# Transformer layers with attention, convolution and a product-key expert feed-forward

A Trainium2 kernel in Tile, and a series of changes to it. Each change is traced through the code, then its result is given.

The kernel keeps the activations in `xT` in SBUF and multiplies them with streamed weight units, each split into a high and a low F32R half, so that `mm3` forms a product from three matmuls. Attention, convolution and expert selection are Python generators; `Merge` interleaves them with the main projections by the modelled times of `Clock`, and that fixes the order in which instructions are written. The expert phase picks 16 candidates per head. It treats the first 128 tokens row by row with gathered expert rows (`row_step`) and the other 384 densely in 16 octaves (`weighted`, `mix`). Tile derives semaphores and slot releases from the accesses, and `tc.manual_schedule()` keeps the written order.

## The inputs

The reference program's inputs, by name, type and shape:

~~~text
x: float32 [1, 512, 1024]
attn_norm_w: float32 [1, 1024]
w_in: float32 [1, 1024, 3072]
q_norm_w: float32 [1, 64]
k_norm_w: float32 [1, 64]
rel_bias: float32 [1, 8, 257]
conv_w: float32 [1, 3, 256]
out_norm_w: float32 [1, 1024]
w_out: float32 [1, 1024, 1024]
ffn_norm_w: float32 [1, 1024]
w_gate: float32 [1, 1024, 2816]
w_up: float32 [1, 1024, 2816]
w_down: float32 [1, 2816, 1024]
positions_2: int32 [1, 512]
norm1_g_2: float32 [1, 1024]
w_in_2: float32 [1, 1024, 5376]
b_in_2: float32 [1, 5376]
conv_w_2: float32 [1, 31, 1024]
conv_b_2: float32 [1, 1024]
conv_ln_g_2: float32 [1, 1024]
conv_ln_b_2: float32 [1, 1024]
w_conv_out_2: float32 [1, 1024, 1024]
attn_sinks_2: float32 [1, 16]
w_attn_o_2: float32 [1, 1024, 1024]
w_out_2: float32 [1, 1024, 1024]
norm2_g_2: float32 [1, 1024]
w_peer_q_2: float32 [1, 1024, 2048]
peer_sub_keys_2: float32 [1, 8, 2, 128, 128]
peer_u_2: float32 [1, 16384, 1024]
peer_v_2: float32 [1, 16384, 1024]
final_g_2: float32 [1024]
~~~

## The kernel

This version passes the check below. Parts that the changes do not touch are left out, as marked.

~~~python
import math
from itertools import chain
from contextlib import ExitStack
import numpy as np
import concourse.bass as bass
import concourse.tile as tile
from concourse import mybir
F32 = mybir.dt.float32
F32R = mybir.dt.float32r
BF16 = mybir.dt.bfloat16
I32 = mybir.dt.int32
U32 = mybir.dt.uint32
AF = mybir.ActivationFunctionType
ALU = mybir.AluOpType
AX = mybir.AxisListType
PSUM = bass.MemoryType.PSUM
DRAM = bass.MemoryType.DRAM
P = 128
T = 512
D = 1024
KT = 8
NB = 4
EPS = 1e-6
NEG = -1e30
NFF = 22
NOCT = 16
TBB = 5
NWARM = 12
LAT = 0.2
SEQ1 = "vg01ga23gggg"
GSP = (0, 2, 4, 8)
NPOST = 2
CVG = (1, 3, 5, 7)
PRE1 = ((0,), (3, 4, 1, 2), (6,), (5, 7))
TC = 16
TD = T - P
NTC = TD // TC
NRES = 2
VORD = list(range(NOCT - 1, NOCT - 1 - NRES, -1)) + list(range(NOCT - NRES))
PAR = {}
_n = 0
# ... lines 42 to 46 left out
NPAR = _n
U_GLU = 24 + 8 + 66
NU_BASE = U_GLU + 42 + 24 + 16
class Clock:
    def __init__(self):
        self.free = dict(PE=7.0, V=7.0, S=7.0, G=7.0)
        self.ready = {}
    @staticmethod
    def cost(kind, name, out, ins):
        n = out.free_size()
        if kind == "V":
            if name in ("tensor_reduce", "max", "max_index"):
                n = ins[-1].free_size()
            two = all(x.dtype == BF16 for x in (out, *ins))
            return 0.07 + n / (1920 if two else 960)
        if kind == "S":
            return 0.2 + n / 1400
        if kind == "G":
            return 0.95 if n <= 64 else 0.1 + n * 0.0022
        return max(n, 256) / 2400 if ins[-1].dtype != F32 else 0.03 + n / 600
    def op(self, kind, name, args, kw):
        aps = [x for x in (*args, *kw.values()) if isinstance(x, bass.AP)]
        out, ins = aps[0], aps[1:]
        get = self.at
        start = max([self.free[kind]] + [get(x) for x in ins if kind != "PE" or x is not out])
        end = start + self.cost(kind, name, out, ins or aps)
        self.free[kind] = end
        for x in [out] + ([kw["accum_out"]] if "accum_out" in kw else []):
            self.put(x, end + LAT)
    def put(self, x, when):
        lo, hi = self.span(x)
        r = self.ready.setdefault(x.tensor.name, [])
        r[:] = [e for e in r if e[0] < lo or e[1] > hi] + [(lo, hi, when)]
    @staticmethod
    def span(x):
        lo = x.offset % x.ap[0][0]
        return lo, lo + 1 + sum((n - 1) * step for step, n in x.ap[1:])
    def at(self, *aps):
        t = 0.0
        for x in aps:
            r = self.ready.get(x.tensor.name)
            if r:
                lo, hi = self.span(x)
                t = max([t] + [e[2] for e in r if e[0] < hi and e[1] > lo])
        return t
    def room(self, kind, slack, *aps):
        return lambda: max(self.free[kind] - slack, self.at(*aps) if aps else 0.0)
class Engine:
    def __init__(self, clk, kind, eng):
        self._c, self._k, self._e = clk, kind, eng
    def __getattr__(self, name):
        f = getattr(self._e, name)
        def call(*args, **kw):
            self._c.op(self._k, name, args, kw)
            return f(*args, **kw)
        return call
class Merge:
    def __init__(self, clk, **width):
        self.clk = clk
        self.width = width
        self.active = []
        self.queue = {k: [] for k in width}
    def spawn(self, lane, gen):
        self.queue[lane].append(gen)
        self.fill(lane)
    def fill(self, lane):
        while self.queue[lane] and sum(e[2] == lane for e in self.active) < self.width[lane]:
            self.active.append([self.clk.free["PE"], self.queue[lane].pop(0), lane])
    @staticmethod
    def when(e):
        return e[0]() if callable(e[0]) else e[0]
    def side(self):
        s = min(self.active, key=self.when)
        try:
            r = next(s[1])
        except StopIteration:
            self.active = [e for e in self.active if e is not s]
            self.fill(s[2])
            return
        s[0] = self.clk.free["PE"] if r is None else r
    def run(self, gen):
        out = []
        def top():
            out.append((yield from gen))
        for x in top():
            if isinstance(x, tuple):
                while any(e[2] in x for e in self.active):
                    self.side()
            elif callable(x):
                while not x():
                    self.side()
            else:
                while self.active and min(map(self.when, self.active)) <= max(self.clk.free["PE"], x):
                    self.side()
        return out[0]
def body(tc, a):
    nc = tc.nc
    clk = Clock()
    V, S, G, PE = (Engine(clk, k, e) for k, e in (("V", nc.vector), ("S", nc.scalar), ("G", nc.gpsimd),
                                                  ("PE", nc.tensor)))
    at, room = clk.at, clk.room
    with ExitStack() as ctx:
        ctx.enter_context(tc.manual_schedule())
        def mkpool(stack, name, **k):
            return stack.enter_context(tc.tile_pool(name=name, bufs=1, **k))
# ... lines 152 to 155 left out
        def slot(name, dt=F32):
            return ap.tile([P, KT, T], dt, tag="slot", name=name, bufs=2)
        dr = mkpool(ctx, "dr", space=DRAM)
        preload = lambda i: nc.scalar.preload_act_table_set(i)
        xT = cst.tile([P, KT, T], F32, name="xT")
        x_in = a["x_t"].rearrange("p (k t) -> p k t", k=KT)
        par = cst.tile([P, NPAR], F32, name="par")
        nc.scalar.dma_start(par, a["par"])
        nc.sync.dma_start(xT[:, 0], x_in[:, 0])
        def pc(name, i=0, n=1):
            c = PAR[name][0] + i
            return par[:, c:c + n]
        ones = cst.tile([P, P], F32, name="ones")
        V.memset(ones, 1.0)
        nones = cst.tile([P, P], F32, name="nones")
        V.memset(nones, -1.0)
        half = cst.tile([P, 64], F32, name="half")
        V.memset(half, -0.5)
        ident = cst.tile([P, P], F32, name="ident")
        G.affine_select(ident, ones, pattern=[[1, P]], base=0, channel_multiplier=-1,
                        compare_op=ALU.is_equal, fill=0.0)
        ntri = cst.tile([P, P], F32, name="ntri")
        G.affine_select(ntri, nones, pattern=[[-1, P]], base=0, channel_multiplier=1,
                        compare_op=ALU.is_ge, fill=0.0)
        AHEAD = 2
        NU = NU_BASE + 256
# ... lines 182 to 184 left out
        def lo_eng(i):
            return G if NU_BASE <= i < NU_BASE + 128 and not gates_on[0] else V
        def src(i):
            if i < NU_BASE:
                return a["w"], i // 2
            i -= NU_BASE
            return (a["u"], i // 2) if i < 128 else (a["v"], (i - 128) // 2)
        def feed(upto_unit):
            upto_unit = min(upto_unit, NU)
            while st["split"] < upto_unit:
                i = st["split"]
                while st["dma"] < min(i + 3, NU):
                    j = st["dma"]
                    t, n = src(j)
                    raws[j // 2] = wp.tile([P, 2, D], F32, tag="raw", name=f"raw{j}", bufs=2)
# ... lines 200 to 212 left out
                hi = wp.tile([P, D], F32R, tag="whi", name=f"w{i}h", bufs=3)
                lo = wp.tile([P, D], F32R, tag="wlo", name=f"w{i}l", bufs=3)
# ... lines 215 to 225 left out
                st["split"] += 1
        def unit(ahead=AHEAD):
            i = st["use"]
            feed(i + 1 + ahead)
            st["use"] += 1
            return parts.pop(i)
        prod_n = [0]
        cur = [None]
        def prod():
            if prod_n[0] % 8 == 0:
                cur[0] = unit()
            c = (prod_n[0] % 8) * P
            prod_n[0] += 1
            return cur[0][0][:, c:c + P], cur[0][1][:, c:c + P]
        def mm3(out, lh, ll, rh, rl, first, last):
            PE.matmul(out, lh, rl, start=first, stop=False)
            PE.matmul(out, ll, rh, start=False, stop=False)
            PE.matmul(out, lh, rh, start=False, stop=last)
# ... lines 244 to 250 left out
        NPS = 8
        def t2(name, dt=F32):
            return wk.tile([P, T], dt, tag="t2", name=name, bufs=NT2)
        def pmm(name):
            return psm.tile([P, T], F32, tag="ps", name=name, bufs=NPS)
# ... lines 256 to 260 left out
        def linear(hs, name):
            o = pmm(name)
            n = len(hs)
            for k in range(n):
                lh, ll = prod()
                yield at(lh, ll, *hs[k])
                mm3(o[:, T - hs[k][0].free_size():], lh, ll, hs[k][0], hs[k][1], k == 0, k == n - 1)
            return o
        def split(src, name, scale=None, lo_eng=V):
            h, l = t2(name + "h", F32R), t2(name + "l", F32R)
            if scale is None:
                S.activation(h, src, AF.Copy)
                lo_eng.tensor_tensor(l, src, h.bitcast(F32), ALU.subtract)
            else:
                S.activation(h, src, AF.Copy, scale=scale)
                lo_eng.scalar_tensor_tensor(l, src, scale, h.bitcast(F32), ALU.mult, ALU.subtract)
            return h, l
        def sumsq(acc, xk, k, name, E=V):
            if k == 0:
                acc = hx.tile([P, T], F32, tag="acc", name=name + "acc")
                S.activation(acc, xk, AF.Square)
            else:
                sq = t2(f"{name}sq{k}")
                S.activation(sq, xk, AF.Square)
                E.tensor_tensor(acc, acc, sq, ALU.add)
            return acc
        def rms_steps(acc, name, out):
            acc = acc if isinstance(acc, tuple) else (acc,)
            yield at(*acc)
            s_ = psd(name + "st")
            for b in range(NB):
                for e in acc:
                    PE.matmul(s_[:, b:b + 1], e[:, b * P:(b + 1) * P], ones[:, 0:1],
                              start=e is acc[0], stop=e is acc[-1])
            v = hx.tile([P, 2, NB], F32, tag="r4", name=name + "v", bufs=2)
            V.tensor_scalar(v[:, 0], s_[:, :NB], 1.0 / D, EPS, ALU.mult, ALU.add)
            G.tensor_tensor(v[:, 1], v[:, 0], half[:, :NB], ALU.pow)
            yield at(v)
            rb = psd(name + "rb")
            for b in range(NB):
                PE.transpose(rb[:, b * P:(b + 1) * P], v[:, 1, b:b + 1].to_broadcast([P, P]), ident)
            r = t2("lnr") if name == "ln" else hx.tile([P, T], F32, tag="rt", name=name + "r", bufs=1)
            S.activation(r, rb, AF.Copy)
            out[:] = [v[:, 1], r]
        def norm_in(k, wname, nxt):
            if k == 0:
                cur_n[:] = [slot(wname + "h", F32R), slot(wname + "l", F32R)]
            h, l = cur_n[0][:, k], cur_n[1][:, k]
            S.activation(h, xT[:, k, :], AF.Copy, scale=pc(wname, k))
            V.scalar_tensor_tensor(l, xT[:, k, :], pc(wname, k), h.bitcast(F32), ALU.mult, ALU.subtract)
            nxt.append((h, l))
# ... lines 312 to 317 left out
        def group_norm(*gs):
            st_ = []
            for g in gs:
# ... lines 321 to 323 left out
                s_ = wk.tile([P, 3, NB], F32, tag="gst", name=f"gst{g}", bufs=6)
# ... lines 325 to 333 left out
        def y_transpose(k):
            pt = psd(f"yT{k}")
            for b in range(NB):
                PE.transpose(pt[:, b * P:(b + 1) * P], y_tok[k][:, b, :], ident)
            ys[k] = split(pt, f"ys{k}", scale=pc("out_norm", k))
        Q = {}
# ... lines 340 to 387 left out
        def load_tb(h):
            if h < 8:
                tbs[h] = wk.tile([P, 256], F32, tag="tb", name=f"tb{h}", bufs=TBB)
                nc.sync.dma_start(tbs[h], a["tb"][h])
                G.memset(tbs[h][0:64, 192:256], NEG)
        def ch_head(h):
# ... lines 394 to 396 left out
            sm = wk.tile([P, 2, NB], F32, tag="sm", name=f"sm{h}", bufs=5)
            for qb in range(NB):
# ... lines 399 to 408 left out
                m = wk.tile([P, 1], F32, tag="m", name=f"m{h}{qb}", bufs=8)
# ... lines 410 to 436 left out
        def conv_side(c, ac):
            yield at(ac)
            pt = psd(f"cvt{c}")
            for b in range(NB):
                PE.transpose(pt[:, b * P:(b + 1) * P], ac[:, b * P:(b + 1) * P], ident)
            V.tensor_copy(y_tok[6 + c], pt.rearrange("p (b d) -> p b d", b=NB))
            yield at(y_tok[6 + c])
            yield from group_norm(12 + 2 * c, 13 + 2 * c)
            yield at(y_tok[6 + c])
            y_transpose(6 + c)
# ... lines 447 to 457 left out
        qkr = wk.tile([P, 2, 8, NB], F32, name="qkr")
        qkw = cst.tile([P, 1], F32, name="qkw")
        V.scalar_tensor_tensor(qkw, pc("qn"), 0.125, pc("kn"), ALU.mult, ALU.mult)
        bsel = wk.tile([P, 2], F32, name="bsel")
# ... lines 462 to 477 left out
        def qk_stat(s, i, sq):
# ... lines 479 to 482 left out
            tmp = wk.tile([P, NB, 2], F32, tag="qkv", name=f"qkv{s}{i}", bufs=2)
# ... lines 484 to 496 left out
        def qk_pair(i, sqs):
            yield from qk_stat(0, i, sqs[0])
            yield from qk_stat(1, i, sqs[1])
            for h in (2 * i, 2 * i + 1):
                mg.spawn("at", ch_head(h))
# ... lines 502 to 586 left out
        def residual(hs, name, wname, nxt, pre=()):
            acc = None
            for m in range(KT):
                o = pre[m] if m < len(pre) else (yield from linear(hs, f"{name}{m}"))
                V.tensor_tensor(xT[:, m, :], xT[:, m, :], o, ALU.add)
                norm_in(m, wname, nxt)
                acc = sumsq(acc, xT[:, m, :], m, name)
            return acc
# ... lines 595 to 612 left out
        cos_t = wk.tile([P, T], F32, name="cos_t")
        sin_t = wk.tile([P, T], F32, name="sin_t")
        hpi = wk.tile([P, 1], F32, name="hpi")
        V.memset(hpi, math.pi / 2)
        def rope_tables():
            yield clk.free["PE"] + 10.0
            pi_ = wk.tile([P, T], I32, tag="t2", name="posi", bufs=NT2)
# ... lines 620 to 638 left out
        perm = wk.tile([P, P], F32, name="perm")
# ... lines 640 to 644 left out
        identb = wk.tile([P, P], BF16, name="identb")
        V.tensor_copy(identb, ident)
        band = wk.tile([P, 2, 4 * P], BF16, name="band")
        zb = wk.tile([P, P], BF16, name="zb")
# ... lines 649 to 659 left out
        nsk = wk.tile([P, 16], F32, name="nsk")
        V.tensor_scalar(nsk, pc("sinks", 0, 16), -1.0, None, ALU.mult)
        onesd = wk.tile([P, P], F32, name="onesd")
# ... lines 663 to 690 left out
        def layer_norm():
# ... lines 692 to 696 left out
            mu = s1["g"]
            S.activation(mu, mup, AF.Copy)
            yield at(mu)
            acc = None
            for i in range(KT):
                (V, G)[i % 2].tensor_tensor(cys[i], cys[i], mu, ALU.subtract)
                acc = sumsq(acc, cys[i], i, "ln")
                yield room("V", 1.0)
            lr = []
            yield from rms_steps(acc, "ln", lr)
            for i in range(KT):
                V.scalar_tensor_tensor(cys[i], cys[i], pc("ln_g", i), lr[1], ALU.mult, ALU.mult)
                S.activation(cys[i], cys[i], AF.Silu, bias=pc("ln_b", i))
                cs.append(split(cys[i], f"cs{i}", lo_eng=(V, G)[i % 2]))
                yield room("V", 1.0)
            s1.clear()
            cys.clear()
        kt2, v2, q2 = [], [], [None] * KT
        def rope(t, name, put):
            yield at(t)
            rot = psd(name + "rot")
            PE.matmul(rot, perm, t, start=True, stop=True)
            t_ = t2(name + "r")
            G.tensor_tensor(t_, t, cos_t, ALU.mult)
            V.tensor_tensor(t, rot, sin_t, ALU.mult)
            G.tensor_tensor(t_, t_, t, ALU.add)
            put(t_)
            yield at(t_)
        def v_tok(vt):
            yield at(vt)
            pt = psd("vtok")
            for b in range(NB):
                PE.transpose(pt[:, b * P:(b + 1) * P], vt[:, b * P:(b + 1) * P], ident)
            v = t2("v2")
            S.activation(v, pt, AF.Copy)
            v2[:] = [v[:, b * P:(b + 1) * P] for b in range(NB)]
        os_ = [None] * KT
        def swa(i):
            q, k = q2[i], kt2[0]
            oq = t2(f"oq{i}")
            for n, (pr, e) in enumerate(((0, 0), (0, 1), (1, 0), (1, 1))):
                rows = slice(e * 64, e * 64 + 64)
                head = 2 * i + e
                sc = psd(f"w{i}{n}")
                sv = sc.rearrange("p (b k) -> p b k", b=2)
                PE.matmul(sc, identb, band[:, pr], start=True, stop=False, skip_group_check=True)
                for b in range(2):
                    qb = 2 * pr + b
                    k0 = max(qb - 1, 0) * P
                    PE.matmul(sv[:, b, (P if qb == 0 else 0):], q[rows, qb * P:(qb + 1) * P],
                              k[rows, k0:(qb + 1) * P], start=False, stop=True, skip_group_check=True)
                m = wk.tile([P, 6, 2], F32, tag="m2", name=f"m2{i}{n}", bufs=8)
                sink = nsk[:, head:head + 1].to_broadcast([P, 2])
                V.tensor_reduce(m[:, 0], sv, axis=AX.X, op=ALU.max, negate=True)
                V.scalar_tensor_tensor(m[:, 1], m[:, 0], 0.125, sink, ALU.mult, ALU.min)
                V.tensor_tensor(m[:, 2], m[:, 1], sink, ALU.subtract)
                S.activation(m[:, 3], m[:, 2], AF.Exp)
                s = t2(f"p{i}{n}")
                for b in range(2):
                    S.activation(s[:, b * 256:b * 256 + 256], sv[:, b], AF.Exp, scale=0.125, bias=m[:, 1, b:b + 1],
                                 accum_out=m[:, 4, b:b + 1])
                yield at(s)
                V.tensor_tensor(m[:, 5], m[:, 3], m[:, 4], ALU.add)
                V.reciprocal(m[:, 5], m[:, 5])
                pt = psd(f"pt2{i}{n}")
                c0 = P if pr == 0 else 0
                for c in range(c0 // P, 4):
                    PE.transpose(pt[:, c * P:(c + 1) * P], s[:, c * P:(c + 1) * P], ident)
                pT = t2(f"pT2{i}{n}")
                if e:
                    S.activation(pT[:, c0:], pt[:, c0:], AF.Copy)
                else:
                    V.tensor_copy(pT[:, c0:], pt[:, c0:])
                yield at(pT)
                o = psd(f"o2{i}{n}")
                for b in range(2):
                    qb = 2 * pr + b
                    cs_ = [c for c in range(2) if qb - 1 + c >= 0]
                    for c in cs_:
                        PE.matmul(o[:, b * 64:(b + 1) * 64], pT[:, (2 * b + c) * P:(2 * b + c + 1) * P],
                                  v2[qb - 1 + c][:, e * 64:(e + 1) * 64], start=c == cs_[0], stop=c == 1)
                V.tensor_tensor(oq.rearrange("p (b e d) -> p b e d", b=NB, e=2)[:, 2 * pr:2 * pr + 2, e],
                                o[:, :P].rearrange("p (b d) -> p b d", b=2),
                                m[:, 5][:, :, None].to_broadcast([P, 2, 64]), ALU.mult)
                yield None
            yield at(oq)
            pt = psd(f"oT{i}")
            for b in range(NB):
                PE.transpose(pt[:, b * P:(b + 1) * P], oq[:, b * P:(b + 1) * P], ident)
            os_[i] = split(pt, f"os{i}")
            q2[i] = None
        def block2():
# ... lines 789 to 793 left out
            S.activation(kr, kr, AF.Identity, bias=pc("b_in", 24))
            mg.spawn("at", rope(kr, "k2", kt2.append))
            o = yield from linear(ns, "v2")
            vt = t2("vt")
# ... lines 798 to 801 left out
            def some(upto_):
                while len(gates_) < upto_:
                    i = len(gates_)
                    n, base = (("ga", 34), ("gc", 26))[i // 8]
                    o = yield from linear(ns, f"{n}{i % 8}")
                    t = t2(f"{n}{i % 8}")
                    V.tensor_tensor(t, o, rr[1], ALU.mult)
                    gates_.append((t, base + i % 8))
            for i2 in range(0, KT, 2):
# ... lines 811 to 815 left out
                    def put(r, i=i):
                        q2[i] = r
                    mg.spawn("at", chain(rope(t, f"q2{i}", put), swa(i)))
                us = []
                for i in (i2, i2 + 1):
# ... lines 821 to 825 left out
                    V.tensor_tensor(sg, og, rr[1], ALU.mult)
                    us.append((u, sg))
                for i in (i2, i2 + 1):
                    u, sg = us[i - i2]
# ... lines 830 to 851 left out
            for i in range(KT):
# ... lines 853 to 856 left out
                ga[i] = gc[i] = None
                ms.append(split(t, f"ms{i}"))
            cs.clear()
            return (yield from residual(ms, "wo2", "norm2", hp))
        hp = []
        acc = run(block2())
        cos_t = sin_t = None
        ph.close()
        ph = ExitStack()
        pps.close()
        NPS = 6
# ... lines 868 to 872 left out
        NT2 = 7
        h2 = []
        h2tok = psm.tile([P, D], F32, name="h2tok")
        h2t = [h2tok]
        def norm2():
            h2h = h2pool.tile([P, KT, TD], F32R, name="h2h")
            h2l = h2pool.tile([P, KT, TD], F32R, name="h2l")
            for k in range(KT):
                t = t2(f"h2n{k}")
                S.activation(t, xT[:, k, :], AF.Copy, scale=pc("norm2", k))
                G.tensor_tensor(t, t, rr[1], ALU.mult)
                S.activation(h2h[:, k], t[:, P:], AF.Copy)
                G.tensor_tensor(h2l[:, k], t[:, P:], h2h[:, k].bitcast(F32), ALU.subtract)
                h2.append((h2h[:, k], h2l[:, k]))
                yield at(t) + 1.0
                PE.transpose(h2tok[:, k * P:(k + 1) * P], t[:, :P], ident)
                yield room("G", 1.0)
        NROW = 4
        eid = rowp.tile([P, P], I32, name="eid")
        eg = rowp.tile([P, P], F32, name="eg")
        ea = rowp.tile([P, P], F32, name="ea")
        bufs_ = []
        fetched = [0]
        def row_buf(n):
            return bufs_[n % NROW]
        def fetch_row(upto):
            while fetched[0] < min(upto, 2 * P):
                n = fetched[0]
                t = a["vn"] if n >= P else a["un"]
                nc.gpsimd.indirect_dma_start(row_buf(n), None, t,
                                             bass.IndirectOffsetOnAxis(ap=eid[:, n % P:n % P + 1], axis=0))
                start = max(clk.free["G"], at(row_buf(n), eid))
                clk.free["G"] = start + 1.2
                clk.put(row_buf(n), start + 5.0)
                fetched[0] += 1
        rows = [0]
        def row_step():
            n = rows[0]
            rows[0] += 1
            fetch_row(n + NROW)
            r, e = row_buf(n), ea[:, n % P:n % P + 1]
            if n < P:
                V.tensor_tensor_reduce(r, r, h2t[0], 1.0, 0.0, ALU.mult, ALU.add, e)
            elif n == P:
                V.tensor_scalar(yts[0], r, e, None, ALU.mult)
            else:
                V.scalar_tensor_tensor(yts[0], r, e, yts[0], ALU.mult, ALU.add)
            if n == P - 1:
                S.activation(ea, ea, AF.Gelu)
                V.tensor_tensor(ea, ea, eg, ALU.mult)
        def u_rows():
            while rows[0] < P:
                fetch_row(rows[0] + NROW)
                yield room("V", 0.3, row_buf(rows[0]))
                row_step()
        iota = wk.tile([P, P], F32, name="iota")
        G.iota(iota, pattern=[[1, P]], base=0, channel_multiplier=0, allow_small_or_imprecise_dtypes=True)
        iota2 = wk.tile([P, P, 2], BF16, name="iota2")
        V.tensor_copy(iota2, iota[:, :, None].to_broadcast([P, P, 2]))
        stop_ = wk.tile([P, 2, NB, 8, 16], F32, name="stop_")
        itop_ = wk.tile([P, 2, NB, 8, 16], BF16, name="itop_")
        iu = wk.tile([P, NB, 16], U32, name="iu")
        IJG = wk.tile([P, NB, 3, P], F32, name="IJG")
        iota16 = wk.tile([P, 16, 16], BF16, name="iota16")
        V.tensor_copy(iota16, iota[:, 0:16, None].to_broadcast([P, 16, 16]))
        def top16(vals, idx, x):
            V.max(vals[:, 0:8], x)
            V.max_index(idx[:, 0:8], vals[:, 0:8], x)
            V.match_replace(x, vals[:, 0:8], x, -3.0e38)
            V.max(vals[:, 8:16], x)
            V.max_index(idx[:, 8:16], vals[:, 8:16], x)
        skeys = []
        def load_sk(h):
            if h < 8:
                skeys.append(wk.tile([P, 2, P], F32, tag="sk", name=f"skeys{h}", bufs=2))
                nc.sync.dma_start(skeys[-1], a["sk"].rearrange("p (l n) -> p l n", l=16)[:, 2 * h:2 * h + 2])
        load_sk(0)
        load_sk(1)
        def head_lists(h, qs):
            sk = skeys.pop(0)
            load_sk(h + 2)
            yield at(*qs)
            for c in range(2):
                s_ = psd(f"sk{h}{c}")
                for b in range(NB):
                    PE.matmul(s_[:, b * P:(b + 1) * P], qs[c][:, b * P:(b + 1) * P], sk[:, c, :],
                              start=True, stop=True)
                sc = t2(f"skc{h}{c}")
                S.activation(sc, s_, AF.Copy)
                yield room("V", 1.5, sc)
                for b in range(NB):
                    top16(stop_[:, c, b, h], iu[:, b], sc[:, b * P:(b + 1) * P])
                    yield room("V", 1.5)
                V.tensor_copy(itop_[:, c, :, h], iu)
        NFULL = 3
        NC1 = NFULL * 16
        NCAND = NC1 + (16 - NFULL) * 4
        def block_best(b):
            s0, s1 = stop_[:, 0, b], stop_[:, 1, b]
            ca = wk.tile([P, 8, NCAND], F32, tag="ca", name=f"ca{b}", bufs=1)
            for rows, cols, part in ((slice(0, NFULL), 16, ca[:, :, :NC1]), (slice(NFULL, 16), 4, ca[:, :, NC1:])):
                n = rows.stop - rows.start
                V.tensor_tensor(part.rearrange("p h (i j) -> p h i j", j=cols),
                                s0[:, :, rows, None].to_broadcast([P, 8, n, cols]),
                                s1[:, :, None, :cols].to_broadcast([P, 8, n, cols]), ALU.add)
            best = wk.tile([P, 2, 8, 16], F32, tag="best", name=f"best{b}", bufs=1)
            pos = wk.tile([P, 5, 8, 16], U32, tag="pos", name=f"pos{b}", bufs=1)
            for h in range(8):
                top16(best[:, 0, h], pos[:, 0, h], ca[:, h])
                yield room("V", 1.5)
            V.tensor_tensor(best[:, 1], best[:, 0], best[:, 0, :, 0:1].to_broadcast([P, 8, 16]), ALU.subtract)
            S.activation(best[:, 1], best[:, 1], AF.Exp)
            for k, (n, op) in enumerate(((4, ALU.logical_shift_right), (15, ALU.bitwise_and),
                                         (2, ALU.logical_shift_right), (3, ALU.bitwise_and))):
                V.tensor_scalar(pos[:, 1 + k], pos[:, 0], n, None, op)
            far = wk.tile([P, 8, 16], F32, tag="far", name=f"far{b}", bufs=1)
            V.tensor_scalar(far, pos[:, 0], float(NC1), None, ALU.is_ge)
            d = wk.tile([P, 2, 8, 16], F32, tag="dpos", name=f"dpos{b}", bufs=1)
# ... lines 991 to 993 left out
            ab = wk.tile([P, 2, 8, 16], BF16, tag="pab", name=f"pab{b}", bufs=1)
            V.tensor_tensor(ab, d, pos[:, 1:3], ALU.add)
            yield room("V", 1.5)
            for c in range(2):
                for h in (slice(0, 4), slice(4, 8)):
                    eq = wk.tile([P, 4, 16, 16], BF16, tag="eq", name=f"eq{b}{c}{h.start}", bufs=1)
# ... lines 1000 to 1004 left out
                    V.tensor_tensor(IJG[:, b, c].rearrange("p (h k) -> p h k", h=8)[:, h], eq[:, :, 0], eq[:, :, 1],
                                    ALU.add)
                    yield room("V", 1.5)
            sm = wk.tile([P, 2, 8], F32, tag="bsum", name=f"bsum{b}", bufs=1)
            V.tensor_reduce(sm[:, 0], best[:, 1], axis=AX.X, op=ALU.add)
            V.reciprocal(sm[:, 1], sm[:, 0])
            V.tensor_tensor(IJG[:, b, 2].rearrange("p (h k) -> p h k", h=8), best[:, 1],
                            sm[:, 1, :, None].to_broadcast([P, 8, 16]), ALU.mult)
            if b == 0:
                V.scalar_tensor_tensor(eid, IJG[:, 0, 0], float(P), IJG[:, 0, 1], ALU.mult, ALU.add)
                V.tensor_copy(eg, IJG[:, 0, 2])
                mg.spawn("rw", u_rows())
            yield room("V", 1.5)
        g_dr = dr.tile([NOCT, P, NTC, 8, TC], F32, name="g_dr")
        a_dr = [dr.tile([P, 8, TD], F32, name=f"a_dr{o}") for o in range(NOCT - NRES)]
        def gates():
            TG, GLAG = 8, 2.5
            gates_on[0] = True
            for b in range(1, NB):
                yield at(IJG[:, b]) + GLAG
                pt = psd(f"ijg{b}")
                for c in range(3):
                    PE.transpose(pt[:, c * P:(c + 1) * P], IJG[:, b, c], ident)
                ijb = wk.tile([P, 5, P], BF16, tag="ijb", name=f"ijb{b}", bufs=2)
                rest = wk.tile([P, P], F32, tag="grest", name=f"grest{b}", bufs=1)
                S.activation(ijb[:, 0:3], pt[:, :3 * P].rearrange("p (c t) -> p c t", c=3), AF.Copy)
                V.tensor_tensor(rest, pt[:, 2 * P:3 * P], ijb[:, 2], ALU.subtract)
                S.activation(ijb[:, 3], rest, AF.Copy)
                V.tensor_tensor(ijb[:, 4], rest, ijb[:, 3], ALU.subtract)
                yield room("V", 2.0, ijb)
                def hots(t0):
                    shape = [P, TG // 2, P, 2]
                    col = lambda c: (ijb[:, c, t0:t0 + TG].rearrange("p (a e) -> p a e", e=2)[:, :, None, :]
                                     .to_broadcast(shape))
                    tiles = [wk.tile(shape, BF16, tag=f"hot{c}", name=f"hot{c}_{b}{t0}", bufs=1 if c == 1 else 2)
                             for c in range(5)]
                    for c in range(5):
                        if c < 2:
                            V.tensor_tensor(tiles[c], iota2[:, None].to_broadcast(shape), col(c), ALU.is_equal)
                        else:
                            V.tensor_tensor(tiles[c], tiles[1], col(c), ALU.mult)
                        yield room("V", 2.0)
                    return tiles
                nxt = yield from hots(0)
                for t0 in range(0, P, TG):
                    cur_t = nxt
                    if t0 + TG < P:
                        nxt = yield from hots(t0 + TG)
                    if t0 % TC == 0:
                        stage = wk.tile([P, P, TC], F32, tag="stage", name=f"stage{b}{t0}", bufs=2)
                    for t4 in range(0, TG, 4):
                        yield at(*cur_t) + GLAG
                        gp = psd(f"gp{b}{t0}{t4}").rearrange("p (t j) -> p t j", t=4)
                        for t in range(4):
                            o, e = divmod(t4 + t, 2)
                            for c in (4, 3, 2):
                                PE.matmul(gp[:, t], cur_t[0][:, o, :, e], cur_t[c][:, o, :, e], start=c == 4,
                                          stop=c == 2)
                        t = (t0 + t4) % TC
                        S.activation(stage[:, :, t:t + 4].rearrange("p j t -> p t j"), gp, AF.Copy)
                    if (t0 + TG) % TC == 0:
                        n = ((b - 1) * P + t0) // TC
                        nc.scalar.dma_start(g_dr[:, :, n].rearrange("o i j t -> i o j t"),
                                            stage.rearrange("p (o j) t -> p o j t", o=NOCT))
        aocts = {}
        acts = []
        def peer_u():
            mg.spawn("ln", rms_steps(acc, "n4", rr))
            for h in range(8):
                qs = []
                for c in range(2):
                    o = yield from linear(hp, f"pq{h}{c}")
                    if h + c == 0:
                        yield ("ln",)
                        mg.spawn("ln", norm2())
                    t = t2(f"pqs{h}{c}")
                    V.tensor_tensor(t, o, rr[1], ALU.mult)
                    qs.append(t)
                mg.spawn("ls", head_lists(h, qs))
            yield ("ln",)
            hp.clear()
            cur_n.clear()
            for i in range(2):
                s_ = slot(f"last{i}").rearrange("p k t -> p (k t)")
                acts.append(s_[:, :KT * TD].rearrange("p (k t) -> p k t", k=KT))
                bufs_.append(s_[:, KT * TD:])
            bufs_.extend(rowp.tile([P, D], F32, name=f"row{i}") for i in range(NROW - 2))
            for b in range(NB):
                mg.spawn("ls", block_best(b))
            mg.spawn("ls", gates())
            for o in range(NOCT):
                ao = acts[o % 2]
                if o >= NOCT - NRES:
                    aocts[o] = ao
                for j in range(8):
                    if o == NOCT - 1 and j == 4:
                        yield ("ls",)
                        last_phase()
                    if o == NOCT - 1 and j == 7:
                        first_v.append(weighted(0, 0))
                    r = yield from linear(h2, f"u{o}{j}")
                    S.activation(ao[:, j], r[:, P:], AF.Gelu)
                if o < NOCT - NRES:
                    nc.scalar.dma_start(a_dr[o], ao)
        octs = {}
        yts = []
        def last_phase():
            nonlocal wk, ph, NT2
            ph.close()
            ph = ExitStack()
            ctx.enter_context(ph)
            wk = mkpool(ph, "wk3")
            NT2 = 12
            yts.append(wk.tile([P, D], F32, name="yt"))
            h2t.append(wk.tile([P, D], F32, name="h2s"))
            S.activation(h2t[1], h2tok, AF.Copy)
            del h2t[0]
            fetch_g(0)
        def fetch_g(n):
            if n < NOCT:
                go = wk.tile([P, NTC, 8, TC], F32, tag="goct", name=f"goct{n}", bufs=2)
                nc.sync.dma_start(go, g_dr[VORD[n]])
                octs[n] = go
        def fetch_a(n):
            if n < NOCT and VORD[n] not in aocts:
                aocts[VORD[n]] = acts[(n + 1) % 2]
                nc.sync.dma_start(aocts[VORD[n]], a_dr[VORD[n]])
        def weighted(n, j):
            ao, go = aocts[VORD[n]], octs[n]
            w, h, l = t2(f"wv{n}{j}"), t2(f"wv{n}{j}h", F32R), t2(f"wv{n}{j}l", F32R)
            d = slice(P, T)
            V.tensor_tensor(w[:, d].rearrange("p (c t) -> p c t", c=NTC),
                            ao[:, j].rearrange("p (c t) -> p c t", c=NTC), go[:, :, j, :], ALU.mult)
            S.activation(h[:, d], w[:, d], AF.Copy)
            V.tensor_tensor(l[:, d], w[:, d], h[:, d].bitcast(F32), ALU.subtract)
            if n == 0 and j == 0:
                S.activation(l[:, :P], ident, AF.Copy, scale=0.0)
            return h, l
        first_v = []
        run(peer_u())
        h2.clear()
        h2p.close()
        pps.close()
        psm = mkpool(ctx, "psm3", space=PSUM)
        psd = pmm = lambda name: psm.tile([P, T], F32, tag="acc", name=name, bufs=8)
        acc8 = [psm.tile([P, T], F32, tag="acc", name=f"acc{m}", bufs=8) for m in range(KT)]
        def mix(m, q, first, last):
            wh, wl, vh, vl = q
            c = slice(m * P, (m + 1) * P)
            d = slice(P, T)
            e = slice(0, T) if first else d
            PE.matmul(acc8[m][:, e], vh[:, c], wl[:, e], start=first, stop=False)
            PE.matmul(acc8[m][:, d], vl[:, c], wh[:, d], start=False, stop=False)
            PE.matmul(acc8[m][:, d], vh[:, c], wh[:, d], start=False, stop=last)
        NLAST, LAG = 3, 2
        row0, yt = rows[0], yts[0]
        for n in range(NOCT):
            fetch_g(n + 1)
            fetch_a(n + 1)
            for j in range(8 if n < NOCT - 1 else 8 - NLAST):
                q = (first_v.pop() if first_v else weighted(n, j)) + unit()
                while rows[0] < min(2 * P, row0 + 4 + (n * 8 + j) * (2 * P - row0) // (8 * NOCT - 12)):
                    row_step()
                for m in range(KT):
                    mix(m, q, n == 0 and j == 0, False)
            if n < NOCT - 1:
                del octs[n], aocts[VORD[n]]
        qs = [weighted(NOCT - 1, j) + unit(1) for j in range(8 - NLAST, 8)]
        sqs = []
        for m in range(KT + LAG):
            if m < KT:
                for q in qs[:-1]:
                    mix(m, q, False, False)
            m -= LAG
            if m < 0:
                continue
            PE.matmul(acc8[m][:, :P], yt[:, m * P:(m + 1) * P], ident, start=False, stop=False)
            mix(m, qs[-1], False, True)
            V.tensor_tensor(xT[:, m, :], xT[:, m, :], acc8[m], ALU.add)
            sqs.append(t2(f"finsq{m}"))
            S.activation(sqs[m], xT[:, m, :], AF.Square)
            if 0 < m < KT - 2:
                G.tensor_tensor(sqs[0], sqs[0], sqs[m], ALU.add)
            if m % 3 == 2:
                S.activation(xT[:, m, :], xT[:, m, :], AF.Copy, scale=pc("final", m))
        V.tensor_tensor(sqs[0], sqs[0], sqs[KT - 2], ALU.add)
        acc8 = None
# ... lines 1192 to 1194 left out
        for m in range(KT):
            if m % 3 == 2:
                G.tensor_tensor(xT[:, m, :], xT[:, m, :], rr[1], ALU.mult)
            else:
                V.scalar_tensor_tensor(xT[:, m, :], xT[:, m, :], pc("final", m), rr[1], ALU.mult, ALU.mult)
            (nc.sync, nc.scalar)[m % 2].dma_start(out[:, m], xT[:, m, :])
def units_of(w):
    K, M = w.shape
    return list(w.reshape(K // P, P, M // P, P).transpose(2, 0, 1, 3).reshape(-1, 8, P, P)
                .transpose(0, 2, 1, 3).reshape(-1, P, 1024))
def units_nat(w):
    K, M = w.shape
    per = 1024 // M
    return list(w.reshape(K // (P * per), per, P, M).transpose(0, 2, 1, 3).reshape(-1, P, 1024))
def pair(us):
    return np.stack(us).reshape(-1, 2, P, 1024).transpose(0, 2, 1, 3).reshape(-1, P, 2048)
def col(v):
    return np.asarray(v).reshape(-1, P).T
def layout(inp):
# ... lines 1214 to 1251 left out
    def put(name, v):
        c, n = PAR[name]
        assert v.shape == (P, n), (name, v.shape)
        par[:, c:c + n] = v
# ... lines 1256 to 1258 left out
    put("qn", np.tile(f["q_norm_w"][0], 2)[:, None])
    put("kn", np.tile(f["k_norm_w"][0], 2)[:, None])
# ... lines 1261 to 1274 left out
    put("inv", np.tile(inv, 4)[:, None])
# ... lines 1276 to 1287 left out
def kernel(**inputs):
# ... lines 1289 to 1292 left out
    for name, v in layout(inputs).items():
        v = np.ascontiguousarray(v)
        arrays[f"in_{name}"] = v
        aps[name] = nc.dram_tensor(f"in_{name}", v.shape, mybir.dt.from_np(v.dtype), kind="ExternalInput").ap()
    aps["out"] = nc.dram_tensor("out_t", (P, KT * T), F32, kind="ExternalOutput").ap()
# ... lines 1298 to 1303 left out
~~~

## The check

Each version is built for the chip and then run in the instruction-level simulator with its race detector on. The run must end, and the outputs must be finite and agree with the reference within bounds. A version can fail by a data race (a PSUM bank conflict among them), a semaphore race, a deadlock, NaN or inf, wrong values, a read of memory that it has not written, or a refusal by the build. The simulator fills memory that was never written with NaN and refuses most reads of bytes that still belong to an earlier tile. Tile gives a tile its slot at its first write; tiles of one tag take their slots in the order in which the code first writes them, while other ready work may be reordered; a deadlock over slots is found when the kernel is built.

## Change 1, to the kernel above

~~~diff
--- before.py
+++ after.py
@@ -873,7 +873,6 @@
         NT2 = 7
         h2 = []
         h2tok = psm.tile([P, D], F32, name="h2tok")
-        h2t = [h2tok]
         def norm2():
             h2h = h2pool.tile([P, KT, TD], F32R, name="h2h")
             h2l = h2pool.tile([P, KT, TD], F32R, name="h2l")
@@ -905,26 +904,21 @@
                 clk.free["G"] = start + 1.2
                 clk.put(row_buf(n), start + 5.0)
                 fetched[0] += 1
-        rows = [0]
-        def row_step():
-            n = rows[0]
-            rows[0] += 1
-            fetch_row(n + NROW)
-            r, e = row_buf(n), ea[:, n % P:n % P + 1]
-            if n < P:
-                V.tensor_tensor_reduce(r, r, h2t[0], 1.0, 0.0, ALU.mult, ALU.add, e)
-            elif n == P:
-                V.tensor_scalar(yts[0], r, e, None, ALU.mult)
+        def u_rows():
+            for n in range(P):
+                fetch_row(n + NROW)
+                r = row_buf(n)
+                yield room("V", 0.3, r)
+                V.tensor_tensor_reduce(r, r, h2tok, 1.0, 0.0, ALU.mult, ALU.add, ea[:, n:n + 1])
+            S.activation(ea, ea, AF.Gelu)
+            V.tensor_tensor(ea, ea, eg, ALU.mult)
+        def v_row(n):
+            fetch_row(P + n + NROW)
+            r, yt = row_buf(P + n), yts[0]
+            if n == 0:
+                V.tensor_scalar(yt, r, ea[:, 0:1], None, ALU.mult)
             else:
-                V.scalar_tensor_tensor(yts[0], r, e, yts[0], ALU.mult, ALU.add)
-            if n == P - 1:
-                S.activation(ea, ea, AF.Gelu)
-                V.tensor_tensor(ea, ea, eg, ALU.mult)
-        def u_rows():
-            while rows[0] < P:
-                fetch_row(rows[0] + NROW)
-                yield room("V", 0.3, row_buf(rows[0]))
-                row_step()
+                V.scalar_tensor_tensor(yt, r, ea[:, n:n + 1], yt, ALU.mult, ALU.add)
         iota = wk.tile([P, P], F32, name="iota")
         G.iota(iota, pattern=[[1, P]], base=0, channel_multiplier=0, allow_small_or_imprecise_dtypes=True)
         iota2 = wk.tile([P, P, 2], BF16, name="iota2")
@@ -1101,6 +1095,7 @@
                         yield ("ls",)
                         last_phase()
                     if o == NOCT - 1 and j == 7:
+                        yield ("rw",)
                         first_v.append(weighted(0, 0))
                     r = yield from linear(h2, f"u{o}{j}")
                     S.activation(ao[:, j], r[:, P:], AF.Gelu)
@@ -1116,9 +1111,6 @@
             wk = mkpool(ph, "wk3")
             NT2 = 12
             yts.append(wk.tile([P, D], F32, name="yt"))
-            h2t.append(wk.tile([P, D], F32, name="h2s"))
-            S.activation(h2t[1], h2tok, AF.Copy)
-            del h2t[0]
             fetch_g(0)
         def fetch_g(n):
             if n < NOCT:
@@ -1157,14 +1149,16 @@
             PE.matmul(acc8[m][:, d], vl[:, c], wh[:, d], start=False, stop=False)
             PE.matmul(acc8[m][:, d], vh[:, c], wh[:, d], start=False, stop=last)
         NLAST, LAG = 3, 2
-        row0, yt = rows[0], yts[0]
+        rows = [0]
+        yt = yts[0]
         for n in range(NOCT):
             fetch_g(n + 1)
             fetch_a(n + 1)
             for j in range(8 if n < NOCT - 1 else 8 - NLAST):
                 q = (first_v.pop() if first_v else weighted(n, j)) + unit()
-                while rows[0] < min(2 * P, row0 + 4 + (n * 8 + j) * (2 * P - row0) // (8 * NOCT - 12)):
-                    row_step()
+                while rows[0] < min(P, 4 + (n * 8 + j) * 66 // 64):
+                    v_row(rows[0])
+                    rows[0] += 1
                 for m in range(KT):
                     mix(m, q, n == 0 and j == 0, False)
             if n < NOCT - 1:
~~~

The change has `u_rows` do all P u-row reductions straight from `h2tok`, drops the `h2s` copy, waits on lane `"rw"` before `weighted(0, 0)`, and moves v rows to `v_row`. Two things are to be checked: whether every read of `h2tok` is issued before `pps.close()` frees its PSUM, and whether the new quota brings `rows[0]` to P before `yt` feeds the closing matmuls.

`block_best(0)` spawns `u_rows` on lane "rw". At `o == NOCT - 1`, `j == 4`, `yield ("ls",)` has drained every `block_best`, so `u_rows` is spawned by then. At `j == 7`, `yield ("rw",)` makes `run` call `side()` until no "rw" entry is active. That covers all 128 reductions, the Gelu and the product with `eg`. `pps.close()` stands after `run(peer_u())`, and `v_row` does not name `h2tok`. Every reader of `h2tok` is therefore issued before its banks pass on, and `acc8` waits only for work issued earlier.

The step number `n * 8 + j` runs from 0 to 124. The quota `4 + (n * 8 + j) * 66 // 64` is 127 at step 120 and 128 at step 121, so `rows[0]` reaches P with three steps left, before the closing matmuls read `yt`. `v_row(0)` writes all of `yt`, and later rows add to it. `u_rows` ends with 131 rows fetched; `v_row(0)` fetches row 131 into buffer 3, whose row 127 already has its reduction issued.

Verdict: it passes the check.

Result: the version passed the check.

## Change 2, to the kernel above

~~~diff
--- before.py
+++ after.py
@@ -35,6 +35,8 @@
 TC = 16
 TD = T - P
 NTC = TD // TC
+WAHEAD = 2
+PACE = 3.5
 NRES = 2
 VORD = list(range(NOCT - 1, NOCT - 1 - NRES, -1)) + list(range(NOCT - NRES))
 PAR = {}
@@ -921,10 +923,13 @@
                 S.activation(ea, ea, AF.Gelu)
                 V.tensor_tensor(ea, ea, eg, ALU.mult)
         def u_rows():
+            due = clk.free["PE"]
             while rows[0] < P:
                 fetch_row(rows[0] + NROW)
-                yield room("V", 0.3, row_buf(rows[0]))
+                yield room("V", 1.5, row_buf(rows[0]))
+                due = max(due + PACE, clk.free["PE"] - 2 * PACE)
                 row_step()
+                yield due
         iota = wk.tile([P, P], F32, name="iota")
         G.iota(iota, pattern=[[1, P]], base=0, channel_multiplier=0, allow_small_or_imprecise_dtypes=True)
         iota2 = wk.tile([P, P, 2], BF16, name="iota2")
@@ -982,6 +987,7 @@
                 yield room("V", 1.5)
             V.tensor_tensor(best[:, 1], best[:, 0], best[:, 0, :, 0:1].to_broadcast([P, 8, 16]), ALU.subtract)
             S.activation(best[:, 1], best[:, 1], AF.Exp)
+            gates_on[0] = True
             for k, (n, op) in enumerate(((4, ALU.logical_shift_right), (15, ALU.bitwise_and),
                                          (2, ALU.logical_shift_right), (3, ALU.bitwise_and))):
                 V.tensor_scalar(pos[:, 1 + k], pos[:, 0], n, None, op)
@@ -1010,6 +1016,7 @@
             V.reciprocal(sm[:, 1], sm[:, 0])
             V.tensor_tensor(IJG[:, b, 2].rearrange("p (h k) -> p h k", h=8), best[:, 1],
                             sm[:, 1, :, None].to_broadcast([P, 8, 16]), ALU.mult)
+            gates_on[0] = False
             if b == 0:
                 V.scalar_tensor_tensor(eid, IJG[:, 0, 0], float(P), IJG[:, 0, 1], ALU.mult, ALU.add)
                 V.tensor_copy(eg, IJG[:, 0, 2])
@@ -1101,7 +1108,8 @@
                         yield ("ls",)
                         last_phase()
                     if o == NOCT - 1 and j == 7:
-                        first_v.append(weighted(0, 0))
+                        for i in range(WAHEAD):
+                            list(weighted(i))
                     r = yield from linear(h2, f"u{o}{j}")
                     S.activation(ao[:, j], r[:, P:], AF.Gelu)
                 if o < NOCT - NRES:
@@ -1120,27 +1128,33 @@
             S.activation(h2t[1], h2tok, AF.Copy)
             del h2t[0]
             fetch_g(0)
-        def fetch_g(n):
-            if n < NOCT:
-                go = wk.tile([P, NTC, 8, TC], F32, tag="goct", name=f"goct{n}", bufs=2)
-                nc.sync.dma_start(go, g_dr[VORD[n]])
-                octs[n] = go
-        def fetch_a(n):
-            if n < NOCT and VORD[n] not in aocts:
-                aocts[VORD[n]] = acts[(n + 1) % 2]
-                nc.sync.dma_start(aocts[VORD[n]], a_dr[VORD[n]])
-        def weighted(n, j):
+        def fetch_g(n, quarters=range(4)):
+            for q in quarters if n < NOCT else ():
+                if q == 0:
+                    octs[n] = wk.tile([P, NTC, 8, TC], F32, tag="goct", name=f"goct{n}", bufs=2)
+                c = slice(q * NTC // 4, (q + 1) * NTC // 4)
+                nc.sync.dma_start(octs[n][:, c], g_dr[VORD[n]][:, c])
+        def fetch_a(n, q):
+            o = VORD[min(n, NOCT - 1)]
+            if n < NOCT and (q > 0 or o not in aocts) and n >= NRES:
+                aocts[o] = acts[(n + 1) % 2]
+                nc.sync.dma_start(aocts[o][:, 2 * q:2 * q + 2], a_dr[o][:, 2 * q:2 * q + 2])
+        ready = {}
+        def weighted(i):
+            n, j = divmod(i, 8)
             ao, go = aocts[VORD[n]], octs[n]
-            w, h, l = t2(f"wv{n}{j}"), t2(f"wv{n}{j}h", F32R), t2(f"wv{n}{j}l", F32R)
+            w, h, l = t2(f"wv{i}"), t2(f"wv{i}h", F32R), t2(f"wv{i}l", F32R)
             d = slice(P, T)
             V.tensor_tensor(w[:, d].rearrange("p (c t) -> p c t", c=NTC),
                             ao[:, j].rearrange("p (c t) -> p c t", c=NTC), go[:, :, j, :], ALU.mult)
             S.activation(h[:, d], w[:, d], AF.Copy)
+            yield
             V.tensor_tensor(l[:, d], w[:, d], h[:, d].bitcast(F32), ALU.subtract)
-            if n == 0 and j == 0:
+            if i == 0:
                 S.activation(l[:, :P], ident, AF.Copy, scale=0.0)
-            return h, l
-        first_v = []
+            if j == 7:
+                del octs[n]
+            ready[i] = h, l
         run(peer_u())
         h2.clear()
         h2p.close()
@@ -1158,18 +1172,27 @@
             PE.matmul(acc8[m][:, d], vh[:, c], wh[:, d], start=False, stop=last)
         NLAST, LAG = 3, 2
         row0, yt = rows[0], yts[0]
-        for n in range(NOCT):
-            fetch_g(n + 1)
-            fetch_a(n + 1)
-            for j in range(8 if n < NOCT - 1 else 8 - NLAST):
-                q = (first_v.pop() if first_v else weighted(n, j)) + unit()
-                while rows[0] < min(2 * P, row0 + 4 + (n * 8 + j) * (2 * P - row0) // (8 * NOCT - 12)):
-                    row_step()
-                for m in range(KT):
-                    mix(m, q, n == 0 and j == 0, False)
-            if n < NOCT - 1:
-                del octs[n], aocts[VORD[n]]
-        qs = [weighted(NOCT - 1, j) + unit(1) for j in range(8 - NLAST, 8)]
+        NV = 8 * NOCT
+        for i in range(NV - NLAST):
+            n, j = divmod(i, 8)
+            if j < 4:
+                fetch_g(n + 1, (j,))
+            if 2 <= j < 6:
+                fetch_a(n + 1, j - 2)
+            quota = min(2 * P, row0 + 4 + i * (2 * P - row0) // (NV - 12))
+            w = weighted(i + WAHEAD)
+            next(w)
+            if rows[0] < quota:
+                row_step()
+            list(w)
+            while rows[0] < quota:
+                row_step()
+            q = ready.pop(i) + unit()
+            for m in range(KT):
+                mix(m, q, i == 0, False)
+        for i in range(NV - NLAST + WAHEAD, NV):
+            list(weighted(i))
+        qs = [ready.pop(i) + unit(1) for i in range(NV - NLAST, NV)]
         sqs = []
         for m in range(KT + LAG):
             if m < KT:
~~~

The change paces `u_rows`, toggles `gates_on` in `block_best`, loads `goct` and `a_dr` data in quarters, and runs `weighted` as a generator `WAHEAD` steps ahead of `mix`. Two things are to be checked: whether each quarter lands in `octs` or `acts` after its old contents' last read and before its `weighted` reads it, and whether twelve `t2` slots suffice for the tiles held in `ready`.

At step `i` = 8n + j the loop issues a quarter of `octs[n + 1]` for j = 0 to 3, six of its 24 chunks each, and two rows of the next `acts` for j = 2 to 5. `weighted(i + WAHEAD)` first reads octave n + 1 at j = 6, after all eight loads. The `goct` slot and the `acts` half being overwritten belonged to octave n - 1, whose last `weighted` is issued at step 8n - 3, before step 8n. Tile orders the loads after those reads. `n >= NRES` leaves the two resident octaves alone.

Each `weighted` takes three `t2` tiles, and `w` is finished once `l` is formed. While index i + 2 is formed, the pairs of i and i + 1 make four and its own tiles three; the previous `mix` can hold two more: nine of twelve. A slot waited for belongs to work already issued, so no circle forms. The loop fills `ready` to 126, and the tail adds 127.

Rows that the pacing leaves over pass on through `row0`; the quota reaches `2 * P` by step 116, and `h2t[0]` is then `h2s`.

Verdict: it passes the check.

Result: the version passed the check.

## Change 3, on top of change 2

~~~diff
--- before.py
+++ after.py
@@ -36,7 +36,7 @@
 TD = T - P
 NTC = TD // TC
 WAHEAD = 2
-PACE = 3.5
+PACE = 3.75
 NRES = 2
 VORD = list(range(NOCT - 1, NOCT - 1 - NRES, -1)) + list(range(NOCT - NRES))
 PAR = {}
@@ -60,12 +60,14 @@
             if name in ("tensor_reduce", "max", "max_index"):
                 n = ins[-1].free_size()
             two = all(x.dtype == BF16 for x in (out, *ins))
-            return 0.07 + n / (1920 if two else 960)
+            return (0.24 if name in ("max_index", "match_replace") else 0.15) + n / (1920 if two else 960)
         if kind == "S":
-            return 0.2 + n / 1400
+            return 0.19 + n / 1190
         if kind == "G":
             return 0.95 if n <= 64 else 0.1 + n * 0.0022
-        return max(n, 256) / 2400 if ins[-1].dtype != F32 else 0.03 + n / 600
+        if ins[-1].dtype == BF16:
+            return n / 2240
+        return max(n, 256) / 2240 if ins[-1].dtype != F32 else 0.03 + n / 600
     def op(self, kind, name, args, kw):
         aps = [x for x in (*args, *kw.values()) if isinstance(x, bass.AP)]
         out, ins = aps[0], aps[1:]
@@ -737,16 +739,22 @@
             q, k = q2[i], kt2[0]
             oq = t2(f"oq{i}")
             for n, (pr, e) in enumerate(((0, 0), (0, 1), (1, 0), (1, 1))):
-                rows = slice(e * 64, e * 64 + 64)
                 head = 2 * i + e
-                sc = psd(f"w{i}{n}")
-                sv = sc.rearrange("p (b k) -> p b k", b=2)
-                PE.matmul(sc, identb, band[:, pr], start=True, stop=False, skip_group_check=True)
-                for b in range(2):
-                    qb = 2 * pr + b
-                    k0 = max(qb - 1, 0) * P
-                    PE.matmul(sv[:, b, (P if qb == 0 else 0):], q[rows, qb * P:(qb + 1) * P],
-                              k[rows, k0:(qb + 1) * P], start=False, stop=True, skip_group_check=True)
+                if e == 0:
+                    scs = [psd(f"w{i}{n}{x}") for x in range(2)]
+                    for sc in scs:
+                        PE.matmul(sc, identb, band[:, pr], start=True, stop=False, skip_group_check=True)
+                    for b in range(2):
+                        qb = 2 * pr + b
+                        k0 = max(qb - 1, 0) * P
+                        for x, sc in enumerate(scs):
+                            rows = slice(x * 64, x * 64 + 64)
+                            PE.matmul(sc[:, b * 256 + (P if qb == 0 else 0):(b + 1) * 256],
+                                      q[rows, qb * P:(qb + 1) * P], k[rows, k0:(qb + 1) * P], start=False, stop=True,
+                                      skip_group_check=True)
+                    sc = None
+                sv = scs[e].rearrange("p (b k) -> p b k", b=2)
+                scs[e] = None
                 m = wk.tile([P, 6, 2], F32, tag="m2", name=f"m2{i}{n}", bufs=8)
                 sink = nsk[:, head:head + 1].to_broadcast([P, 2])
                 V.tensor_reduce(m[:, 0], sv, axis=AX.X, op=ALU.max, negate=True)
~~~

The change revises `Clock.cost` and `PACE`, and has `swa` compute the scores of both heads of a pair together into two `psd` tiles kept in `scs`. Two things are to be checked: whether the `psd` slots suffice while `scs[1]` stays held across later allocations, and whether the emission order under the new costs leaves every tag's slots free of a circular wait.

`scs[1]` waits through the `e == 0` pass and is last read by the two `AF.Exp` calls of `e == 1`; `sv` is rebound there. This ends with `block2`; what decides comes later.

`peer_u` projects eight heads without waiting for lane "ls". A head's eight `top16` calls now take 2.29 each, 1.69 of cost and three waits of `LAT` between dependent steps, about 19 with the `itop_` copies. Two `pqs` products and two weight low halves (`lo_eng` gives V) make about 23. PE pays 12.9. The old costs gave about 17 against 12.2, so the lists now fall behind twice as fast. Between head 0's last projection and head 5's, V has some 42 for lists: two of them, and head 2's is just begun.

When head 5's second `pqs` is due, the seven `t2` slots hold head 2's first `skc` and second `pqs`, four `pqs` of heads 3 and 4, and head 5's first. V stops, and the searches freeing `skc` stand behind it. With `AHEAD = 2`, head 6's units are split, but head 7's low halves are behind on V too. The four searches with `peer_u`'s share of V take 13, head 6's projection 11, so PE stops at head 7's projection, ahead of head 2's second `sk` matmuls. Those would free that `pqs` and the key slot head 4's `skeys` load awaits.

Verdict: it deadlocks.

Result: the version deadlocked.

~~~text
DeadlockException: Deadlock detected!
Tile skeys4_9261 (needed by I-9262, InstDMACopy from kernel.py::961) is waiting for a slot of tag 'sk' of pool 'wk2' (bufs=2); all of that tag's slots are held by skeys2_8800, skeys3_9041.
Tile pqs51_9273 (needed by I-9274, InstTensorTensor from kernel.py::105) is waiting for a slot of tag 't2' of pool 'wk2' (bufs=7); all of that tag's slots are held by pqs21_9008, pqs30_9056, pqs31_9097, pqs40_9140, pqs41_9189, pqs50_9227, skc20_9268.
If the tiles on a line above must be live at the same time, raise bufs= for their tag or give some of them another tag.
  line 1329, in kernel: with tile.TileContext(nc) as tc:
~~~

## Change 4, on top of change 2

~~~diff
--- before.py
+++ after.py
@@ -36,7 +36,7 @@
 TD = T - P
 NTC = TD // TC
 WAHEAD = 2
-PACE = 3.5
+PACE = 3.75
 NRES = 2
 VORD = list(range(NOCT - 1, NOCT - 1 - NRES, -1)) + list(range(NOCT - NRES))
 PAR = {}
@@ -60,12 +60,14 @@
             if name in ("tensor_reduce", "max", "max_index"):
                 n = ins[-1].free_size()
             two = all(x.dtype == BF16 for x in (out, *ins))
-            return 0.07 + n / (1920 if two else 960)
+            return (0.24 if name in ("max_index", "match_replace") else 0.15) + n / (1920 if two else 960)
         if kind == "S":
-            return 0.2 + n / 1400
+            return 0.19 + n / 1190
         if kind == "G":
             return 0.95 if n <= 64 else 0.1 + n * 0.0022
-        return max(n, 256) / 2400 if ins[-1].dtype != F32 else 0.03 + n / 600
+        if ins[-1].dtype == BF16:
+            return n / 2240
+        return max(n, 256) / 2240 if ins[-1].dtype != F32 else 0.03 + n / 600
     def op(self, kind, name, args, kw):
         aps = [x for x in (*args, *kw.values()) if isinstance(x, bass.AP)]
         out, ins = aps[0], aps[1:]
@@ -757,6 +759,7 @@
                 for b in range(2):
                     S.activation(s[:, b * 256:b * 256 + 256], sv[:, b], AF.Exp, scale=0.125, bias=m[:, 1, b:b + 1],
                                  accum_out=m[:, 4, b:b + 1])
+                sv = None
                 yield at(s)
                 V.tensor_tensor(m[:, 5], m[:, 3], m[:, 4], ALU.add)
                 V.reciprocal(m[:, 5], m[:, 5])
~~~

The change revises the `Clock.cost` figures for the whole kernel, raises `PACE`, and sets `sv` to None in `swa` after the exponentials. Two things are to be checked: whether the interleaving that `Merge` derives from the new costs leaves the `t2` and `psd` slots free of a circular wait, and whether the score tile, still named by `sc`, is released before `swa` needs its slot again.

Per head, `head_lists` makes eight `top16` calls. Each now takes two `max` at 0.28, three others at 0.37 and three waits of `LAT` between dependent steps, so a list takes about 19 with its copies, where it took about 13.5. From head 0's last projection to head 5's, PE is charged 55 for matmuls and 5 for the lists' own. `peer_u` takes 18 of V in that span for `pqs` products and the low halves that `lo_eng` sends there. The 42 left make two lists and, with their waits for `skc`, little more, so head 2's list is still in its first half.

Head 5's second `pqs` then needs a `t2` slot. The seven are head 2's first `skc` and second `pqs`, four of heads 3 and 4, and head 5's first. `tc.manual_schedule()` keeps the written order on V: the searches of `skc` and head 7's low halves stand behind. The four searches with `peer_u`'s share of V take 13, head 6's projection 11, so PE stops at head 7, before head 2's second `sk` matmuls, which head 4's `skeys` load also awaits.

The score tile is no part of this: its last readers, the exponentials, precede the next `psd` in `swa`.

Verdict: it deadlocks.

Result: the version deadlocked.

~~~text
DeadlockException: Deadlock detected!
Tile skeys4_9261 (needed by I-9262, InstDMACopy from kernel.py::956) is waiting for a slot of tag 'sk' of pool 'wk2' (bufs=2); all of that tag's slots are held by skeys2_8800, skeys3_9041.
Tile pqs51_9273 (needed by I-9274, InstTensorTensor from kernel.py::105) is waiting for a slot of tag 't2' of pool 'wk2' (bufs=7); all of that tag's slots are held by pqs21_9008, pqs30_9056, pqs31_9097, pqs40_9140, pqs41_9189, pqs50_9227, skc20_9268.
If the tiles on a line above must be live at the same time, raise bufs= for their tag or give some of them another tag.
  line 1324, in kernel: with tile.TileContext(nc) as tc:
~~~
